# A change to a kernel

A Trainium2 kernel in raw Bass. Each change is traced through the code before it is run; then its result is given, and at the end why.

## The inputs

From the reference program:

~~~python
D_MODEL = 2048
BATCH = 1
SEQ = 256
DEPTH = 1
DEC_BATCH = 8
DEC_SEQ = 8
PAST_LEN = 2048
PAGE_SIZE = 128
HEAD_DIM = 128
CONV_WIDTH = (D_MODEL * 3) // 8
POOL_WIDTH = D_MODEL // 4
CHUNK_WIDTH = D_MODEL - CONV_WIDTH - POOL_WIDTH
CONV_K = 3
CHUNK = 128
N_CHUNK_HEADS = CHUNK_WIDTH // HEAD_DIM
POOL_WINDOWS = (2, 4, 8, 16)
N_POOL_GROUPS = len(POOL_WINDOWS)
POOL_GROUP_DIM = POOL_WIDTH // N_POOL_GROUPS
POOL_BUF = max(POOL_WINDOWS) - 1
IN_WIDTH = 3 * CONV_WIDTH + 2 * CHUNK_WIDTH + POOL_WIDTH
N_EXPERT_GROUPS = 4
EXPERTS_PER_GROUP = 4
N_EXPERTS = N_EXPERT_GROUPS * EXPERTS_PER_GROUP
TOP_K_EXPERT = 2
D_EXPERT = D_MODEL // 4
ALPHA = (2 * DEPTH) ** 0.25
BETA = (8 * DEPTH) ** -0.25
LN_EPS = 1e-5
kernel_name = "hybrid_conv_chunkmlp_pool_hmoe_step"
_drawn_inputs = setup_inputs
def setup_inputs(seed: int = 0) -> dict:
    key = jax.random.key(seed)
    ks = jax.random.split(key, 26)
    f = jnp.float32
    nrm = lambda k, s: jax.random.normal(k, s, f)
    return {
        "x_prompt": nrm(ks[0], (BATCH, SEQ, D_MODEL)),
        "x_sample": nrm(ks[1], (DEC_BATCH, DEC_SEQ, D_MODEL)),
        "state_conv": nrm(ks[2], (DEPTH, DEC_BATCH, CONV_K - 1, CONV_WIDTH)),
        "state_pool": nrm(ks[3], (DEPTH, DEC_BATCH, POOL_BUF, POOL_WIDTH)),
        "w_in": nrm(ks[4], (DEPTH, D_MODEL, IN_WIDTH)) * D_MODEL ** -0.5,
        "conv_w": nrm(ks[5], (DEPTH, CONV_K, CONV_WIDTH)) * CONV_K ** -0.5,
        "sgu_ln_g": 1.0 + 0.1 * nrm(ks[6], (DEPTH, CHUNK_WIDTH)),
        "sgu_ln_b": 0.01 * nrm(ks[7], (DEPTH, CHUNK_WIDTH)),
        "sgu_w": nrm(ks[8], (DEPTH, N_CHUNK_HEADS, CHUNK, CHUNK)) * CHUNK ** -0.5,
        "sgu_b": 1.0 + 0.1 * nrm(ks[9], (DEPTH, N_CHUNK_HEADS, CHUNK)),
        "pool_w": nrm(ks[10], (DEPTH, N_POOL_GROUPS, POOL_GROUP_DIM, POOL_GROUP_DIM)) * POOL_GROUP_DIM ** -0.5,
        "pool_scale": 1.0 + 0.1 * nrm(ks[11], (DEPTH, POOL_WIDTH)),
        "w_out": nrm(ks[12], (DEPTH, D_MODEL, D_MODEL)) * (D_MODEL ** -0.5 * BETA),
        "ln1_g": 1.0 + 0.1 * nrm(ks[13], (DEPTH, D_MODEL)),
        "ln1_b": 0.01 * nrm(ks[14], (DEPTH, D_MODEL)),
        "router_group_w": nrm(ks[15], (DEPTH, D_MODEL, N_EXPERT_GROUPS)) * D_MODEL ** -0.5,
        "router_group_b": 0.01 * nrm(ks[16], (DEPTH, N_EXPERT_GROUPS)),
        "router_expert_w": nrm(ks[17], (DEPTH, D_MODEL, N_EXPERTS)) * D_MODEL ** -0.5,
        "router_expert_b": 0.01 * nrm(ks[18], (DEPTH, N_EXPERTS)),
        "expert_w_gate": nrm(ks[19], (DEPTH, N_EXPERTS, D_MODEL, D_EXPERT)) * D_MODEL ** -0.5,
        "expert_w_up": nrm(ks[20], (DEPTH, N_EXPERTS, D_MODEL, D_EXPERT)) * D_MODEL ** -0.5,
        "expert_w_down": nrm(ks[21], (DEPTH, N_EXPERTS, D_EXPERT, D_MODEL)) * (D_EXPERT ** -0.5 * BETA),
        "ln2_g": 1.0 + 0.1 * nrm(ks[22], (DEPTH, D_MODEL)),
        "ln2_b": 0.01 * nrm(ks[23], (DEPTH, D_MODEL)),
    }
def setup_inputs(seed=0):
    import zlib
    import numpy as np
    out = dict(_drawn_inputs(seed))
    spreads = {}
    factors = {'sgu_ln_b': 5.804,
     'ln1_b': 3.563,
     'router_group_b': 8.0,
     'router_expert_b': 14.886,
     'ln2_b': 5.779}
    for name, (base, spread) in spreads.items():
        noise = np.random.default_rng([zlib.crc32(name.encode()), seed]).standard_normal(out[name].shape)
        drawn = base * np.exp(spread * noise) if base else spread * noise
        out[name] = __import__('jax').numpy.asarray(drawn.astype(out[name].dtype))
    for name, factor in factors.items():
        out[name] = (out[name] * factor).astype(out[name].dtype)
    return out
~~~

## The kernel

This version passes the check below. Parts that the changes do not touch are left out, as marked.

~~~python
import concourse.bass as bass
from concourse import mybir
FP32 = mybir.dt.float32
F32R = mybir.dt.float32r
INT32 = mybir.dt.int32
ALU = mybir.AluOpType
ACT = mybir.ActivationFunctionType
AXX = mybir.AxisListType.X
P = 128
ALPHA = 2 ** 0.25
EPS = 1e-5
class Tally:
    def __init__(self, sem):
        self.sem, self.value, self.base, self.per = sem, 0, 0, None
    def inc(self, instruction):
        instruction.then_inc(self.sem, 1)
        self.value = self.value + 1
        self.base += 1
        return self.value
    def enter(self, turn, per):
        self.start, self.per = self.base, per
        self.value = self.base + turn * per
    def leave(self, turns):
        assert self.base - self.start == self.per, (self.base - self.start, self.per)
        self.base = self.value = self.start + self.per * turns
def hybrid_trunk_kernel(nc, x_prompt, x_sample, state_conv, state_pool, w_in, conv_w, sgu_ln_g,
# ... lines 27 to 30 left out
    D = x_prompt.shape[2]
    SEQ = x_prompt.shape[1]
    NB, NT = x_sample.shape[0:2]
    NTOK = SEQ + NB * NT
    TILES = [(0, P), (P, P), (SEQ, NTOK - SEQ)]
    KT = D // P
    CONV = state_conv.shape[3]
    POOL = state_pool.shape[3]
    CHW = D - CONV - POOL
    CT, HT, PT = CONV // P, CHW // P, POOL // P
# ... lines 41 to 45 left out
    GW = 2 * P
    CK = 8
    CH = CK * GW
    RING = 3
    G_P, G_V, G_U, G_H, G_C, G_B, G_O = 0, 2, 5, 8, 11, 14, 17
    G_END = G_O + D // GW
    CHUNKS1 = 2 * G_END
    TB0 = 6
# ... lines 54 to 57 left out
    USE = {name: n for n, name in enumerate(uses)}
    USE_O = len(uses)
    C = 64
    HD = D // 2
    HK = KT // 2
# ... lines 63 to 72 left out
    KB = 1024
    base = (nc.sbuf_base + 63) // 64 * 64
    def at(name, offset, shape, dt=FP32):
        return nc.alloc_sbuf_tensor_at(name, shape, dt, offset=base + offset, align_bytes=4)
    RAW0 = 0
    RING_HI = RAW0 + 24 * KB
# ... lines 79 to 81 left out
    XA = T0 + 24 * KB
    XT_B = KT * NTOK * 4
    YT_HI0, YT_LO0 = XA + 2 * XT_B, XA + 3 * XT_B
    MISC = XA + 4 * XT_B + 6 * KB
    raw = [at(f"raw{s}", RAW0 + s * 8 * KB, [P, CH]) for s in range(3)]
    slot_at = [EARLY0, EARLY0 + 16 * KB, T0 + 32 * KB, T0, T0 + 16 * KB, RAW0 + 16 * KB, RAW0 + 32 * KB,
               YT_HI0 + 22 * KB, TOK0, RAW0, XA + 24 * KB]
    gu_w = [at(f"gu_w{s}", slot_at[s], [P, 2, CH]) for s in range(FIRST)]
    down_w = [at(f"down_w{s}", slot_at[s], [P, 2, D]) for s in range(FIRST)]
    aln_g = at("aln_g", RAW0, [P, D])
    aln_b = at("aln_b", RAW0 + 8 * KB, [P, D])
    xg = [at("xg0", MISC - 8 * KB, [P, D]), at("xg1", TOK0 + 16 * KB, [P, D])]
    w_hi = [at(f"w_hi{s}", RING_HI + s * 8 * KB, [P, CH], F32R) for s in range(RING)]
    w_lo = [at(f"w_lo{s}", RAW0 + s * 8 * KB, [P, CH], F32R) for s in range(RING)]
# ... lines 96 to 103 stand in the diff
    zext = at("zext", T0, [P, CT, ZW])
    convt = at("convt", T0 + CT * ZW * 4, [P, CT, NTOK])
    PX0 = T0 + CT * ZW * 4 + CT * ROW
    pext = at("pext", PX0, [P, PT, PW])
# ... lines 108 to 120 left out
    spool_nat = at("spool_nat", YT_HI0 + 12 * ROW, [NB * PBUF, POOL])
    poolw = at("poolw", YT_HI0 + 12 * ROW + POOL * 4, [P, PT, P])
    vT = at("vT", YT_HI0 + 6 * ROW, [P, HT, NTOK])
    pdiff = at("pdiff", YT_LO0, [P, PT, NTOK])
    pnew = at("pnew", YT_LO0 + 4 * ROW, [P, PT, NB * NT])
    mixu = at("mixu", YT_LO0, [P, HT, NTOK])
    sg_g = at("sg_g", YT_LO0 + 6 * ROW, [P, CHW])
    sg_b = at("sg_b", YT_LO0 + 6 * ROW + CHW * 4, [P, CHW])
    z_out = at("z_out", PX0, [2 + 2 * NB, CONV])
# ... lines 130 to 136 stand in the diff
    ln_lo = at("ln_lo", LATE + 14 * KB, [16, 512], F32R)
    ln_hi = at("ln_hi", LATE + 12 * KB, [16, 512], F32R)
    tmp = at("tmp", MISC, [P, PT, NTOK])
    CO = MISC + PT * ROW
    ident = at("ident", CO, [P, P])
    before = at("before", CO + 512, [P, P])
# ... lines 143 to 147 left out
    vmv = at("vmv", CO + 2352, [P, 3, 2])
# ... lines 149 to 152 left out
    xstats = at("xstats", MISC, [P, 3, 8, 6])
# ... lines 154 to 224 left out
    ps = nc.alloc_psum_tensor("ps", [P, 8, 512], FP32)
    S = nc.alloc_semaphore
    act_step = S("act_step")
    raw_full = [S(f"raw_full{s}") for s in range(3)]
    unit_full = [S(f"unit_full{s}") for s in range(FIRST)]
    ring_used = S("ring_used")
    hi_ready, lo_ready = S("hi_ready"), S("lo_ready")
    first_half = S("first_half")
    w_used = S("w_used")
# ... lines 234 to 239 left out
    tb_full = [S(f"tb_full{b}") for b in range(2)]
    tb_free = [S(f"tb_free{b}") for b in range(2)]
    x_full, xhi_ready, xlo_ready = S("x_full"), S("xhi_ready"), S("xlo_ready")
    pair_free = [S(f"pair_free{k}") for k in range(3)]
    dve_step = S("dve_step")
    yhi_ready, ylo_ready = S("yhi_ready"), S("ylo_ready")
    diff_ready, z_ready = S("diff_ready"), S("z_ready")
# ... lines 247 to 252 stand in the diff
    gb_nat_in = S("gb_nat_in")
    rw_ready, sums_ready, both_made = S("rw_ready"), S("sums_ready"), S("both_made")
    norm_ready = S("norm_ready")
    zT_full, zT_ready = S("zT_full"), S("zT_ready")
# ... lines 257 to 284 left out
    def tb(n):
        return n % 2, n // 2 + 1
    def wait_read(eng, *names):
        for name in names:
            b, full = tb(USE[name])
            eng.wait_ge(tb_free[b], full)
    def wait_group_read(eng, g):
        eng.wait_ge(pair_free[g % 3], g // 3 + 1)
    win_v = w_in[0].rearrange("(p t) n -> p t n", t=KT)
# ... lines 294 to 300 stand in the diff
    def small_inputs(sp):
        sp.dma_start(par_nat[0:3 * CT, :], conv_w[0].rearrange("k (j p) -> (k j) p", p=P))\
           .then_inc(par_in, 16)
        sp.dma_start(par_nat[3 * CT:3 * CT + PT, :], pool_scale[0].rearrange("(j p) -> j p", p=P))\
# ... lines 305 to 338 left out
    def sp_program(sp):
        def load_x(i):
            m = TILES[i][1]
            sp.dma_start(tok[0:m, i, :], x_tiles[i]).then_inc(x_in[i], 16)
# ... lines 343 to 345 left out
        for c in range(2 * G_O):
            if c == 3:
                small_inputs(sp)
            if c >= RING:
                sp.wait_ge(w_used, c - RING + 1)
            g, h = c // 2, c % 2
            col = COL_P + GW * g if g < G_V else COL_V - CONV * ((g - G_V) // 3) + GW * ((g - G_V) % 3)
            sp.dma_start(raw[c % 3][:, :].rearrange("p (t n) -> p t n", t=CK),
                         win_v[:, CK * h:CK * h + CK, col:col + GW]).then_inc(raw_full[c % 3], 16)
            if c in (12, 16, 20, 24):
                load_half(sp, (c - 12) // 8, (c - 12) // 4 % 2)
# ... lines 357 to 365 stand in the diff
                if o == 6:
                    sp.wait_ge(ylo_ready, 7)
                    sp.wait_ge(small_out, 16 * (4 + NB))
                load_half(sp, 2 + (o - 4) // 2, o % 2)
    def pool_program(pool):
        pool.memset(ident[:, :], 0.0).then_inc(pool_const, 1)
# ... lines 372 to 383 left out
        pool.affine_select(out=ws_nat[:, :, :], in_=ws_nat[:, :, :], compare_op=ALU.is_ge, fill=0.0,
                           base=0, pattern=[[0, HT], [-1, P]], channel_multiplier=1)\
            .then_inc(pool_const, 1)
# ... lines 387 to 400 stand in the diff
            wl = w_lo[k][:, :].rearrange("p (t n) -> p t n", t=CK)
            for t in range(CK):
                kt = CK * halves[n] + t
                for f in range(2):
                    out = ps[:, 2 * pair + f, 0:NTOK]
                    col = slice(P * f, P * (f + 1))
                    pe.matmul(out, wh[:, t, col], hi[:, kt, :], start=(n == 0 and t == 0), stop=False)
                    pe.matmul(out, wh[:, t, col], lo[:, kt, :], start=False, stop=False)
                    last = pe.matmul(out, wl[:, t, col], hi[:, kt, :], start=False,
                                     stop=(n == 1 and t == CK - 1))
                if t == CK - 1:
                    last.then_inc(w_used, 1)
                if between:
                    between(CK * n + t)
    def first_products(pe):
        hi, lo = xT_hi, xT_lo
        pe.wait_ge(xlo_ready, 12)
        for n in range(2):
            wh = w_hi[n][:, :].rearrange("p (t n) -> p t n", t=CK)
            wl = w_lo[n][:, :].rearrange("p (t n) -> p t n", t=CK)
# ... lines 421 to 424 left out
            for t in range(CK):
# ... lines 426 to 428 left out
                for f in range(2):
                    out, col = ps[:, f, 0:NTOK], slice(P * f, P * (f + 1))
                    pe.matmul(out, wh[:, t, col], hi[:, kt, :], start=(n == 0 and t == 0), stop=False)
                    pe.matmul(out, wh[:, t, col], lo[:, kt, :], start=False, stop=False)
            pe.wait_ge(lo_ready, n + 1)
            for t in range(CK):
                kt = CK * n + t
                for f in range(2):
                    out, col = ps[:, f, 0:NTOK], slice(P * f, P * (f + 1))
                    last = pe.matmul(out, wl[:, t, col], hi[:, kt, :], start=False,
                                     stop=(n == 1 and t == CK - 1))
            last.then_inc(w_used, 1)
    def pe_mixer(pe):
        def bank_of(n, add=0):
            b, full = tb(n)
            if n >= 2:
                pe.wait_ge(tb_free[b], full - 1 + add)
            return b, ps[:, TB0 + b, :]
        pe.wait_ge(pool_const, 6)
        for i, (t0, m) in enumerate(TILES):
            pe.wait_ge(x_in[i], 16)
            for q in range(4):
                n = 4 * i + q
                if n >= 8:
                    pe.wait_ge(xlo_ready, n - 7)
                for t in range(4):
# ... lines 455 to 461 stand in the diff
        b, bank = bank_of(USE["par"])
        n = 3 * CT + PT
        pe.transpose(bank[:, 0:n], par_nat[:, :], ident[0:n, 0:n]).then_inc(tb_full[b], 1)
        pe.wait_ge(state_in, 32)
        b, bank = bank_of(USE["spool"])
        for j in range(PT):
            last = pe.transpose(bank[:, P * j:P * j + NB * PBUF], spool_nat[:, P * j:P * (j + 1)],
                                ident[0:NB * PBUF, 0:NB * PBUF])
        last.then_inc(tb_full[b], 1)
        b, bank = bank_of(USE["sconv"])
# ... lines 472 to 474 left out
        last.then_inc(tb_full[b], 1)
        group_products(pe, 2, X, (0, 1))
        pe.wait_ge(diff_ready, 1)
        for j in range(PT):
            b, bank = bank_of(USE[f"pool{j}"])
            pe.matmul(bank[:, 0:NTOK], poolw[:, j, :], pdiff[:, j, :], start=True, stop=True)\
              .then_inc(tb_full[b], 1)
        b, bank = bank_of(USE["pout0"])
# ... lines 483 to 485 left out
        last.then_inc(tb_full[b], 1)
        b, bank = bank_of(USE["pout1"])
        for j in range(PT):
            last = pe.transpose(bank[0:64, P * j:P * (j + 1)], pnew[:, j, :], ident[:, :])
        last.then_inc(tb_full[b], 1)
        group_products(pe, 3, X, (0, 1))
        pe.wait_ge(pool_const, 11)
        for n, heads in enumerate((range(0, 4), range(4, HT))):
# ... lines 494 to 496 left out
            last.then_inc(tb_full[b], 1)
        b, bank = bank_of(USE["wsb"])
        for h in range(HT):
            last = pe.transpose(bank[0:64, 64 * h:64 * (h + 1)], wsb_nat[:, h, :], ident[0:64, 0:64])
        last.then_inc(tb_full[b], 1)
# ... lines 502 to 504 left out
        for i, (t0, m) in enumerate(TILES):
            for q, heads in enumerate((range(0, 4), range(4, HT))):
# ... lines 507 to 510 left out
                last.then_inc(tb_full[b], 1)
        group_products(pe, 6, X, (0, 1))
        def mix_head(h):
# ... lines 514 to 517 left out
            pe.matmul(bank[:, SEQ:NTOK], vtok[0:64, 2, head], wsbT[:, h, :], start=True, stop=True)\
              .then_inc(tb_full[b], 1)
# ... lines 520 to 524 left out
        group_products(pe, 7, X, (0, 1), between=heads_between)
        with pe.Fori(0, 3) as s:
            for i in range(3):
                group_products(pe, G_H + i, X, (0, 1), s, 3)
        pe.wait_ge(z_ready, 1)
        for n, tiles in enumerate((range(0, 4), range(4, CT))):
            b, bank = bank_of(USE[f"z{n}"])
            for j in tiles:
# ... lines 533 to 563 stand in the diff
        if c >= RING:
            act.wait_ge(w_used, c - RING + 1 + turn * per)
        act.activation(w_hi[k][:, :], raw[k][:, :], ACT.Copy).then_inc(hi_ready, 1)
    def split_lo(dve, c, turn=0, per=0):
        k = c % 3
        if c == 0:
            dve.wait_ge(first_half, 1)
        dve.wait_ge(hi_ready, c + 1 + turn * per)
# ... lines 572 to 580 stand in the diff
        def copy_use(name, out, in_of):
            b, full = tb(USE[name])
            act.wait_ge(tb_full[b], full)
            act.activation(out, in_of(ps[:, TB0 + b, :]), ACT.Copy).then_inc(tb_free[b], 1)
        def copy_group(g, out):
            pair = g % 3
            act.wait_ge(w_used, 2 * g + 2)
# ... lines 588 to 594 stand in the diff
                act.wait_ge(x_full, n + 1)
                act.activation(xT_hi[:, 4 * q:4 * q + 4, t0:t0 + m],
                               ps[:, n % 8, :].rearrange("p (t c) -> p t c", t=4)[:, :, 0:m],
                               ACT.Copy).then_inc(xhi_ready, 1)
        act.wait_ge(raw_full[0], 16)
        act.activation(w_hi[0][:, 0:CH // 2], raw[0][:, 0:CH // 2], ACT.Copy).then_inc(first_half, 1)
        act.activation(w_hi[0][:, CH // 2:CH], raw[0][:, CH // 2:CH], ACT.Copy).then_inc(hi_ready, 1)
        def sample_new(g2, width, hist):
            return g2.rearrange("p j (b t) -> p j b t", b=NB)[:, :, :, hist:hist + NT]
        for g in range(G_O + 1):
            if g > 0:
                split_hi(act, 2 * g)
            if g == 2:
                copy_use("par", parT[:, :], lambda bank: bank[:, 0:3 * CT + PT])
                for j in range(PT):
                    b, full = tb(USE["spool"])
                    act.wait_ge(tb_full[b], full)
                    out = pext[:, j, PBUF + SEQ:PW].rearrange("p (b t) -> p b t", b=NB)
                    act.activation(out[:, :, 0:PBUF],
                                   ps[:, TB0 + b, P * j:P * j + NB * PBUF].rearrange("p (b t) -> p b t", b=NB),
                                   ACT.Copy).then_inc(tb_free[b] if j == PT - 1 else act_step, 1)
# ... lines 616 to 621 left out
            if g in (1, 2):
                k = g - 1
                act.wait_ge(w_used, 2 * k + 2)
                if k == 0:
                    act.wait_ge(dve_step, 1)
                bank2 = ps[:, 2 * k:2 * k + 2, :]
# ... lines 628 to 631 left out
                for f in range(2):
# ... lines 633 to 636 left out
                    last.then_inc(pair_free[k] if f else act_step, 1)
# ... lines 638 to 678 left out
            if g == 17:
                wait_group_read(act, g - 1)
                y_hi(4, 2)
                copy_use("z0", z_out[:, 0:4 * P], lambda bank: bank[0:2 + 2 * NB, :])
                copy_use("z1", z_out[:, 4 * P:CONV], lambda bank: bank[0:2 + 2 * NB, 0:CONV - 4 * P])
                wait_read(act, "z0", "z1")
                act.dma_start(new_conv_prompt[0, 0], z_out[0:2, :]).then_inc(small_out, 16)
                act.dma_start(new_conv_sample[0].rearrange("b r c -> (b r) c"), z_out[2:2 + 2 * NB, :])\
                   .then_inc(small_out, 16)
                act.dma_start(rg_nat[:, :, :], rg_w[0].rearrange("(p t) n -> p t n", t=KT)).then_inc(rw_in, 16)
# ... lines 689 to 722 stand in the diff
        link(dve.memset(pext[:, :, :], 0.0))
        link(dve.memset(vmv[:, :, :], 1.0))
        dve.wait_ge(pool_const, 9)
        link(dve.reciprocal(rcount[:, :], rcount[:, :]))
        for i, (t0, m) in enumerate(TILES):
# ... lines 728 to 739 left out
        for g in range(G_O + 2):
            if g > 0:
                split_lo(dve, 2 * g)
            if g == 3:
                wait_read(dve, "par")
                for j in range(PT):
                    b, full = tb(USE[f"pool{j}"])
                    dve.wait_ge(tb_full[b], full)
                    dve.tensor_scalar(tmp[:, j, :], ps[:, TB0 + b, 0:NTOK],
                                      parT[:, 3 * CT + j:3 * CT + j + 1], None, ALU.mult)\
                       .then_inc(tb_free[b], 1)
# ... lines 751 to 783 left out
            if g == 6:
# ... lines 785 to 793 left out
                for i, (t0, m) in enumerate(TILES):
# ... lines 795 to 797 left out
                    dve.scalar_tensor_tensor(out=vtok[0:m, i, :], in0=vtok[0:m, i, :],
                                             scalar=vrstd[0:m, i:i + 1], in1=sg_b[0:m, :],
                                             op0=ALU.mult, op1=ALU.add).then_inc(vn_ready, 1)
            if g == 7:
                dve.wait_ge(bias_in, 16)
                for h in range(HT):
                    b, full = tb(USE[f"mix{h}"])
                    dve.wait_ge(tb_full[b], full)
# ... lines 806 to 808 left out
                    dve.tensor_tensor(new(mixu[:, h, :]), new(ps[:, TB0 + b, 0:NTOK]),
                                      sgu_bias[:, h:h + 1, 0:NT].to_broadcast([P, NB, NT]), ALU.add)\
                       .then_inc(tb_free[b], 1)
            if g in (7, 8, 9):
                k, pair = g - 7, (g - 2) % 3
                if k == 0:
                    dve.wait_ge(dve_step, steps.value)
                wait_read(dve, f"mix{2 * k}", f"mix{2 * k + 1}")
                dve.wait_ge(w_used, 2 * (g - 2) + 2)
                dve.tensor_tensor(tmp[:, 0:2, :], ps[:, 2 * pair:2 * pair + 2, 0:NTOK],
                                  mixu[:, 2 * k:2 * k + 2, :], ALU.mult).then_inc(pair_free[pair], 1)
# ... lines 820 to 827 left out
            if g in (13, 14, 15):
                k, pair = g - 13, (g - 2) % 3
                wait_group_read(dve, G_H + k)
                dve.wait_ge(w_used, 2 * (g - 2) + 2)
                two = slice(2 * k, 2 * k + 2)
# ... lines 833 to 840 left out
                last.then_inc(pair_free[pair], 1)
# ... lines 842 to 850 left out
            if g == 15:
                link(dve.tensor_copy(zlast[:, :, 0:2], zext[:, :, SEQ:SEQ + 2]))
                for r in range(2):
                    last = dve.tensor_copy(
                        zlast[:, :, 2:].rearrange("p j (b r) -> p j b r", b=NB)[:, :, :, r],
                        zext[:, :, 2 + SEQ:ZW].rearrange("p j (b t) -> p j b t", b=NB)[:, :, :, NT + r])
# ... lines 857 to 859 left out
            for k in {16: (0,), 17: (1, 2)}.get(g, ()):
                src = G_B + k
                pair = src % 3
                dve.wait_ge(w_used, 2 * src + 2)
# ... lines 864 to 897 stand in the diff
        dve.tensor_reduce(fold[:, :], ident[:, :].rearrange("p (j n) -> p n j", j=RQ)[:, 0:NR, :],
                          AXX, ALU.add).then_inc(rw_ready, 1)
        for k, to in enumerate((rw, rwb)):
            part = gb_nat[:, k, :].unsqueeze(2)
            for col, n, w in ((0, NG, rg_nat), (NG, NE, re_nat)):
                last = dve.tensor_tensor(to[:, :, col:col + n], w[:, :, :], part.to_broadcast([P, KT, n]), ALU.mult)
                if k == 0:
                    last.then_inc(rw_ready, 1)
                else:
                    steps.inc(last)
        dve.wait_ge(dve_step, steps.value)
        dve.wait_ge(rw_ready, 4)
        for k, w in enumerate((rw, rwb)):
            dve.tensor_reduce(sums[:, k, :], w[:, :, 0:NR].rearrange("p t n -> p n t"), AXX, ALU.add)\
# ... lines 912 to 922 stand in the diff
        dve.scalar_tensor_tensor(out=norm_bias[:, :], in0=vmv[:, :, 0], scalar=-1.0, in1=vrstd[:, :],
                                 op0=ALU.mult, op1=ALU.mult).then_inc(norm_ready, 1)
        dve.wait_ge(norm_ready, 1)
        return steps, link
    y_tiles = [y_prompt[0, 0:P, :], y_prompt[0, P:SEQ, :], y_sample.rearrange("b t d -> (b t) d")]
    ACC, Y, GU, MS, COUNTS, INFO = 0, 4, 6, 7, 4, 5
# ... lines 929 to 934 left out
    def sp_experts(sp):
        sp.wait_ge(w_used, CHUNKS1)
        order = [EARLY, EARLY + 1, SLOTS, EARLY + 2, SLOTS + 1, SLOTS - 1] + list(range(FIRST, len(ORDER)))
        for i in order:
# ... lines 939 to 945 stand in the diff
            if i == SLOTS + 1:
                sp.wait_ge(raw_made, 1)
            if i >= FIRST:
# ... lines 949 to 960 left out
    def pool_experts(pool):
        pool.wait_ge(ylo_ready, 7)
        for k, src in enumerate((ln1_g, ln1_b)):
            pool.dma_start(gb_nat[:, k, :], src[0].rearrange("(p t) -> p t", t=KT)).then_inc(gb_nat_in, 16)
# ... lines 965 to 972 left out
        pool.wait_ge(w_used, CHUNKS1)
        pool.memset(lgT[:, NTOK:3 * P], 0.0).then_inc(lgT_pad, 1)
# ... lines 975 to 977 left out
        def gather(g):
            pool.wait_ge(xg_zero, g % 2 + 1)
            pool.wait_ge(rows_ready, g + 1)
            pool.indirect_dma_start(
                out=xg[g % 2][:, :], out_offset=None, in_=z_dram,
                in_offset=bass.IndirectOffsetOnAxis(ap=row[g][:, 0:1], axis=0),
                bounds_check=NTOK - 1, oob_is_err=False).then_inc(gathered, 16)
        def scatter(g):
            pool.wait_ge(z_normed, g + 1)
            pool.indirect_dma_start(
                out=y_prompt[0], out_offset=bass.IndirectOffsetOnAxis(ap=row[g][:, 0:1], axis=0),
                in_=xg[g % 2][:, :], in_offset=None,
                bounds_check=SEQ - 1, oob_is_err=False).then_inc(out_done, 16)
            pool.indirect_dma_start(
                out=y_tiles[2], out_offset=bass.IndirectOffsetOnAxis(ap=sample_row[g][:, 0:1], axis=0),
                in_=xg[g % 2][:, :], in_offset=None,
                bounds_check=NTOK - SEQ - 1, oob_is_err=False).then_inc(out_done, 16)
# ... lines 995 to 998 left out
        for n, src in enumerate((ln1_g, ln1_b, ln2_g, ln2_b)):
            pool.dma_start(ln_nat[4 * n:4 * n + 4, :], src[0].rearrange("(q c) -> q c", q=4)).then_inc(ln_nat_in, 16)
        for g in range(NG):
            scatter(g)
            if g + 2 < NG:
# ... lines 1004 to 1012 stand in the diff
                if n >= 8:
                    pe.wait_ge(zT_ready, n - 7)
                for t in range(4):
                    last = pe.transpose(ps[:, n % 8, P * t:P * t + m], tok[0:m, i, 4 * q + t::KT],
                                        ident[0:m, 0:m])
# ... lines 1018 to 1046 left out
        for i, (t0, m) in enumerate(TILES):
# ... lines 1048 to 1052 left out
        for i, (t0, m) in enumerate(TILES):
# ... lines 1054 to 1056 left out
    def pe_experts(pe):
# ... lines 1058 to 1062 left out
        def fill(e, j):
# ... lines 1064 to 1070 left out
            for c in range(4):
                col = HD * (j // 2) + 4 * (j % 2) + c
# ... lines 1073 to 1145 left out
        def down(e, between=None):
# ... lines 1147 to 1149 left out
            for u in range(2):
# ... lines 1151 to 1154 left out
                for q in range(2):
                    for n in range(2):
                        f = 2 * u + n
                        for side in range(2):
                            col = HD * side + 512 * q
# ... lines 1160 to 1204 left out
    def act_router(act):
        def turn(n):
            i, q = divmod(n, 4)
            t0, m = TILES[i]
# ... lines 1209 to 1218 left out
        act.copy(lgT[:, 0:NTOK], ps[:, 5, 0:NTOK]).then_inc(lgT_ready, 1)
        act.wait_ge(gexp_in, 1)
        act.activation(expd[:, :, :], expd[:, :, :], ACT.Exp).then_inc(gexp_out, 1)
    def act_experts(act):
# ... lines 1223 to 1235 left out
        def results(e, turned):
# ... lines 1237 to 1249 left out
            else:
                act.copy(y_sb[:, :].rearrange("p (b c) -> p b c", b=2), ps[:, Y:Y + 2, :]).then_inc(y_ready, 1)
# ... lines 1252 to 1254 left out
        def copy_spread(e, j):
            n = SPREAD[e, j]
            to, col = (aln_g, aln_b, lng, lnb)[n // 2], 1024 * (n % 2)
            act.wait_ge(ln_made, n + 1)
            act.activation(to[:, col:col + 1024].rearrange("p (b c) -> p b c", b=2), ps[:, Y:Y + 2, :], ACT.Copy,
                           scale=ALPHA if n < 4 else 1.0).then_inc(ln_spread, 1)
        act.activation(one_of[:, :], ident[0:16, 0:16], ACT.Copy).then_inc(one_of_ready, 1)
        for j in range(FILLS):
            evict_fill(0, j)
        for e in range(NE):
# ... lines 1265 to 1278 left out
            if e == 2:
                act.wait_ge(ln_nat_in, 16 * 4)
                act.activation(ln_hi[:, :], ln_nat[:, :], ACT.Copy).then_inc(ln_hi_ready, 1)
# ... lines 1282 to 1286 left out
    def dve_router(dve, steps, link):
        def tt(out, a, b, op):
            link(dve.tensor_tensor(out, a, b, op))
        def rows(g):
            dve.tensor_scalar(row[g][:, :], ps[:, INFO, 0:1], BIG, None, ALU.add).then_inc(rows_ready, 1)
# ... lines 1292 to 1315 left out
        dve.scalar_tensor_tensor(out=group_of, in0=not_first[:, :, :], scalar=0.0, in1=is_most[:, :, :],
                                 op0=ALU.is_equal, op1=ALU.mult).then_inc(group_ready, 1)
# ... lines 1318 to 1321 left out
        dve.tensor_tensor(expd4, rows4, most_of[:, :].unsqueeze(2).to_broadcast([P, 3 * LG, 4]),
                          ALU.subtract).then_inc(gexp_in, 1)
# ... lines 1324 to 1329 left out
        link(dve.scalar_tensor_tensor(out=group_rank[:, :, :], in0=ranks[:, :, 0:NG], scalar=1.0,
                                      in1=group_of, op0=ALU.add, op1=ALU.mult))
# ... lines 1332 to 1343 left out
        dve.tensor_tensor(by(mask), by(chosen[:, :, :]), group_of.unsqueeze(3).to_broadcast([P, 3, NG, EG]),
                          ALU.mult).then_inc(member_ready, 1)
# ... lines 1346 to 1361 left out
        dve.wait_ge(dve_step, steps.value)
        link(dve.tensor_tensor(rest[:, :, :], count, ahead[:, :, :], ALU.subtract))
        tt(by(ahead[:, :, :]), by(ahead[:, :, :]), group_rank[:, :, :].unsqueeze(3).to_broadcast(E4), ALU.subtract)
        link(dve.scalar_tensor_tensor(out=ahead[:, :, :], in0=ahead[:, :, :], scalar=1.0, in1=rest[:, :, :],
                                      op0=ALU.add, op1=ALU.subtract))
# ... lines 1367 to 1371 left out
        dve.tensor_scalar(row_no[:, :], token[:, 0:1], BIG + 1.0, None, ALU.add).then_inc(group0_ready, 1)
        return rows
    def dve_experts(dve, steps, link, rows):
# ... lines 1375 to 1381 left out
        def pick(g):
# ... lines 1383 to 1386 left out
            dve.scalar_tensor_tensor(out=order[:, :, :], in0=slots[:, :].unsqueeze(1).to_broadcast([P, EG, P]),
                                     scalar=row_no[:, 0:1],
                                     in1=told[:, g, 1:1 + EG].unsqueeze(2).to_broadcast([P, EG, P]),
                                     op0=ALU.subtract, op1=ALU.is_equal).then_inc(order_ready, 1)
# ... lines 1391 to 1396 left out
        def normalise(g):
            x = xg[g % 2]
            dve.wait_ge(gathered, 16 * g + 16)
            for h in range(2):
                half = slice(HD * h, HD * (h + 1))
                dve.tensor_scalar(x[:, half], x[:, half], told[:, g, 1 + 2 * EG:2 + 2 * EG],
                                  told[:, g, 2 + 2 * EG:3 + 2 * EG], ALU.mult, ALU.add).then_inc(xn_ready, 1)
        def residual_rows(g):
# ... lines 1405 to 1411 left out
            else:
                dve.tensor_tensor(x[:, :], x[:, :], aln_b[:, :], ALU.add).then_inc(rows_scaled, 1)
        def finish(g):
# ... lines 1415 to 1425 left out
            else:
                dve.wait_ge(acc_full, g + 1)
                for b in range(4):
                    col = slice(512 * b, 512 * (b + 1))
# ... lines 1430 to 1482 left out
    def overflow(eng, general, first=None):
# ... lines 1484 to 1490 left out
        for i, (t0, m) in enumerate(TILES):
# ... lines 1492 to 1505 left out
        for i, (t0, m) in enumerate(TILES):
# ... lines 1507 to 1509 left out
    def pe_general(pe):
        pe.wait_ge(all_x1, 3)
        for i, (t0, m) in enumerate(TILES):
            for q in range(4):
# ... lines 1514 to 1516 left out
                for t in range(4):
                    kt = 4 * q + t
                    col = HD * (kt // HK) + kt % HK
# ... lines 1520 to 1549 left out
        for i, (t0, m) in enumerate(TILES):
# ... lines 1551 to 1565 left out
    def dve_general(dve):
        steps = Tally(all_step)
        def link(instruction):
            dve.wait_ge(all_step, steps.inc(instruction))
# ... lines 1570 to 1572 left out
        for i, (t0, m) in enumerate(TILES):
# ... lines 1574 to 1590 left out
        for i, (t0, m) in enumerate(TILES):
# ... lines 1592 to 1598 left out
        for i, (t0, m) in enumerate(TILES):
# ... lines 1600 to 1604 left out
    with nc.Block() as block:
# ... lines 1606 to 1627 left out
        def _(dve):
            steps, link = dve_mixer(dve)
            rows = dve_router(dve, steps, link)
# ... lines 1631 to 1636 left out
def kernel(**inputs):
# ... lines 1638 to 1650 left out
    depth, _, rows, conv = inputs["state_conv"].shape
# ... lines 1652 to 1660 left out
~~~

## The check

Each version is built for the chip and then run in the instruction-level simulator with its race detector on. The run must end, and the outputs must be finite and agree with the reference within bounds. A version can fail by a data race, a semaphore race, a deadlock, NaN or inf, wrong values, a read of memory that it has not written, or a refusal by the build. The simulator fills memory that was never written with NaN and refuses most reads of bytes that still belong to an earlier tile.

## Change 1, to the kernel above

~~~diff
--- before.py
+++ after.py
@@ -96,8 +96,9 @@
     tok = at("tok", TOK0, [P, 3, D])
     xT_hi = at("xT_hi", XA, [P, KT, NTOK], F32R)
     xT_lo = at("xT_lo", XA + XT_B, [P, KT, NTOK], F32R)
-    yT_hi = at("yT_hi", YT_HI0, [P, KT, NTOK], F32R)
-    yT_lo = at("yT_lo", YT_LO0, [P, KT, NTOK], F32R)
+    yT = at("yT", YT_HI0, [P, KT, 2 * NTOK], F32R)
+    PLACE = (0, 1, 2, 8, 9, 10, 3, 4, 5, 11, 12, 13, 6, 7, 14, 15)
+    LO_S, LO_P = NTOK, 2 * NTOK - SEQ
     ROW = NTOK * 4
     ZW = 2 + SEQ + NB * (2 + NT)
     PW = PBUF + SEQ + NB * (PBUF + NT)
@@ -130,7 +131,6 @@
     p_out2 = at("p_out2", T0 + 9216 + PT * P * 4, [64, PT * P])
     par_nat = at("par_nat", PX1 + CT * (2 * NB + 2 + 2 * NB) * 4, [3 * CT + PT, P])
     LATE = XA + 24 * KB
-    mixT = [at(f"mixT{s}", LATE + s * 2 * ROW, [P, 2, NTOK]) for s in range(3)]
     lng = at("lng", LATE, [P, D])
     lnb = at("lnb", LATE + 8 * KB, [P, D])
     ln_nat = at("ln_nat", LATE + 14 * KB, [16, 512])
@@ -247,6 +247,7 @@
     var_ready, std_ready, vn_ready = S("var_ready"), S("std_ready"), S("vn_ready")
     gb_in = S("gb_in")
     small_out = S("small_out")
+    rows_made, rows_summed = S("rows_made"), S("rows_summed")
     copy_out = S("copy_out")
     sp_turns = S("sp_turns")
     rw_in = S("rw_in")
@@ -294,7 +295,14 @@
     wout_v = w_out[0].rearrange("(j p) n -> p j n", p=P)
     COL_P, COL_V = 3 * CONV + 2 * CHW, 3 * CONV + CHW
     x_tiles = [x_prompt[0, 0:P, :], x_prompt[0, P:SEQ, :], x_sample.rearrange("b t d -> (b t) d")]
-    HALF_O = (1, 0)
+    QUARTERS = (2, 3, 0, 1)
+    TO = 4
+    CO_W = CH // TO
+    QO = D // CO_W
+    ROW_BANKS = ((4, 5, 6), (0, 1, 7), (2, 3, 6), (4, 5, 7))
+    def two_of(first):
+        a, b = PLACE[first], PLACE[first + 1]
+        return slice(a, b + 1, b - a)
     def wait_alone(eng, sem, value, turns):
         eng.wait_ge(sem, value)
         eng.sem_inc(turns, 1)
@@ -357,9 +365,9 @@
         for o in range(16):
             c = 2 * G_O + o
             sp.wait_ge(w_used, c - RING + 1)
-            h, col = HALF_O[o % 2], GW * (o // 2)
-            sp.dma_start(raw[c % 3][:, :].rearrange("p (t n) -> p t n", t=CK),
-                         wout_v[:, CK * h:CK * h + CK, col:col + GW]).then_inc(raw_full[c % 3], 16)
+            kq, col = QUARTERS[o % 4], CO_W * (o // 4)
+            sp.dma_start(raw[c % 3][:, :].rearrange("p (t n) -> p t n", t=TO),
+                         wout_v[:, TO * kq:TO * kq + TO, col:col + CO_W]).then_inc(raw_full[c % 3], 16)
             if 4 <= o < 10:
                 if o == 4:
                     sp.wait_ge(w_used, 2 * G_O)
@@ -387,14 +395,12 @@
         pool.affine_select(out=wsb_nat[:, :, :], in_=wsb_nat[:, :, :], compare_op=ALU.is_ge,
                            fill=0.0, base=0, pattern=[[0, HT], [-1, NB * NT]],
                            channel_multiplier=1).then_inc(pool_const, 1)
-    def group_products(pe, g, acts, halves, turn=0, turns_at=0, wait_half=None, between=None):
+    def group_products(pe, g, acts, halves, turn=0, turns_at=0, between=None):
         hi, lo = acts
         pair = g % 3
         if g >= 3:
             pe.wait_ge(pair_free[pair], g // 3 + turn * (turns_at // 3))
         for n in range(2):
-            if n and wait_half:
-                pe.wait_ge(*wait_half)
             k = (2 * g + n) % 3
             pe.wait_ge(lo_ready, 2 * g + n + 1 + turn * (2 * turns_at))
             wh = w_hi[k][:, :].rearrange("p (t n) -> p t n", t=CK)
@@ -455,7 +461,7 @@
                     last = pe.transpose(ps[:, n % 8, P * t:P * t + m], tok[0:m, i, 4 * q + t::KT],
                                         ident[0:m, 0:m])
                 last.then_inc(x_full, 1)
-        X, Y = (xT_hi, xT_lo), (yT_hi, yT_lo)
+        X = (xT_hi, xT_lo)
         first_products(pe)
         group_products(pe, 1, X, (0, 1))
         pe.wait_ge(par_in, 16 * 3)
@@ -533,31 +539,40 @@
                 last = pe.transpose(bank[0:2 + 2 * NB, P * (j % 4):P * (j % 4) + P], zlast[:, j, :],
                                     ident[:, :])
             last.then_inc(tb_full[b], 1)
-        def out_tokens(k, turn=0):
-            wait = pair_free[(G_O + k) % 3], (G_O + k) // 3 + 1 + turn
-            pe.wait_ge(*wait)
-            buf = mixT[k % 3]
-            n = USE_O + 2 * k
-            b, bank = bank_of(n, 3 * turn)
-            b2, bank2 = bank_of(n + 1, 3 * turn)
+        wait_read(pe, "z0", "z1")
+        for q in range(QO):
+            out_rows(pe, q)
+    def out_rows(pe, q):
+        if q == 0:
+            wait_group_read(pe, G_B)
+        elif q == 1:
+            wait_group_read(pe, G_B + 1)
+        elif q == 2:
+            wait_group_read(pe, G_B + 2)
+        if q >= 2:
+            pe.wait_ge(rows_summed, 3 * (q - 1))
+        for n, kq in enumerate(QUARTERS):
+            c = 2 * G_O + 4 * q + n
+            if q == 0:
+                pe.wait_ge(ylo_ready, 4 if n < 2 else 7)
+            pe.wait_ge(lo_ready, c + 1)
+            wh = w_hi[c % 3][:, :].rearrange("p (t n) -> p t n", t=TO)
+            wl = w_lo[c % 3][:, :].rearrange("p (t n) -> p t n", t=TO)
             for i in range(2):
-                for f in range(2):
-                    last = pe.transpose(bank[:, GW * i + P * f:GW * i + P * (f + 1)],
-                                        buf[:, f, P * i:P * (i + 1)], ident[:, :])
-            last.then_inc(tb_full[b], 1)
-            b, bank = b2, bank2
-            for f in range(2):
-                last = pe.transpose(bank[0:64, P * f:P * (f + 1)], buf[:, f, SEQ:NTOK], ident[:, :])
-            last.then_inc(tb_full[b], 1)
-        pe.wait_ge(ylo_ready, 4)
-        group_products(pe, G_O, Y, HALF_O, wait_half=(ylo_ready, 7))
-        with pe.Fori(0, 2) as s:
-            for i in range(3):
-                group_products(pe, G_O + 1 + i, Y, HALF_O, s, 3)
-                out_tokens(i, s)
-        group_products(pe, G_END - 1, Y, HALF_O)
-        out_tokens(6)
-        out_tokens(7)
+                out, rows = ps[:, ROW_BANKS[q][i], :], slice(P * i, P * (i + 1))
+                for t in range(TO):
+                    y = yT[:, PLACE[TO * kq + t], :]
+                    lo = slice(LO_P + P * i, LO_P + P * (i + 1))
+                    pe.matmul(out, y[:, rows], wh[:, t, :], start=(n == 0 and t == 0), stop=False)
+                    pe.matmul(out, y[:, lo], wh[:, t, :], start=False, stop=False)
+                    last = pe.matmul(out, y[:, rows], wl[:, t, :], start=False, stop=(n == 3 and t == TO - 1))
+                if n == 3:
+                    last.then_inc(rows_made, 1)
+            for t in range(TO):
+                out, both_parts = ps[:, ROW_BANKS[q][2], :], yT[:, PLACE[TO * kq + t], SEQ:LO_P]
+                pe.matmul(out, both_parts, wh[:, t, :], start=(n == 0 and t == 0), stop=False)
+                last = pe.matmul(out, both_parts, wl[:, t, :], start=False, stop=(n == 3 and t == TO - 1))
+            last.then_inc(w_used, 1)
     def split_hi(act, c, turn=0, per=0):
         k = c % 3
         act.wait_ge(raw_full[k], 16 * (c // 3 + 1) + turn * (16 * per // 3))
@@ -572,9 +587,7 @@
         dve.tensor_tensor(w_lo[k][:, :], raw[k][:, :], w_hi[k][:, :].bitcast(FP32), ALU.subtract)\
            .then_inc(lo_ready, 1)
     def store_z(eng, k, cols):
-        for n in (USE_O + 2 * (k - 1), USE_O + 2 * (k - 1) + 1):
-            b, full = tb(n)
-            eng.wait_ge(tb_free[b], full)
+        eng.wait_ge(rows_summed, 3 * k)
         for i, (t0, m) in enumerate(TILES):
             eng.dma_start(z_dram[t0:t0 + m, cols], tok[0:m, i, cols]).then_inc(z_stored, 16)
     def act_mixer(act):
@@ -588,7 +601,9 @@
             act.activation(out, ps[:, 2 * pair:2 * pair + 2, 0:NTOK], ACT.Copy)\
                .then_inc(pair_free[pair], 1)
         def y_hi(first, n):
-            act.activation(yT_hi[:, first:first + n, :], tmp[:, 0:n, :], ACT.Copy).then_inc(yhi_ready, 1)
+            for k in range(0, n, 2):
+                last = act.activation(yT[:, two_of(first + k), 0:NTOK], tmp[:, k:k + 2, :], ACT.Copy)
+            last.then_inc(yhi_ready, 1)
         for i, (t0, m) in enumerate(TILES):
             for q in range(4):
                 n = 4 * i + q
@@ -689,34 +704,25 @@
                 act.dma_start(re_nat[:, :, :], re_w[0].rearrange("(p t) n -> p t n", t=KT)).then_inc(rw_in, 16)
                 act.dma_start(rbias[:, 0:NG], rg_b[0:1, :]).then_inc(rw_in, 16)
                 act.dma_start(rbias[:, NG:NG + NE], re_b[0:1, :]).then_inc(rw_in, 16)
-        def copy_out_group(k, turn=0):
-            g = G_O + k
-            pair = g % 3
-            act.wait_ge(w_used, 2 * g + 2 + 6 * turn)
-            if k >= 3 or not isinstance(turn, int):
-                b, full = tb(USE_O + 2 * k + 1)
-                act.wait_ge(tb_full[b], full - 3 + 3 * turn)
-            act.activation(mixT[k % 3][:, :, :], ps[:, 2 * pair:2 * pair + 2, 0:NTOK], ACT.Copy)\
-               .then_inc(pair_free[pair], 1)
-        with act.Fori(0, 2) as s:
-            for i in range(3):
-                split_hi(act, 2 * (G_O + 1 + i), s, 6)
-                split_hi(act, 2 * (G_O + 1 + i) + 1, s, 6)
-                copy_out_group(i, s)
-        split_hi(act, 2 * G_END - 2)
-        split_hi(act, 2 * G_END - 1)
-        copy_out_group(6)
-        store_z(act, 6, slice(0, 6 * GW))
-        copy_out_group(7)
+        for c in range(2 * G_O + 2, CHUNKS1 - 1):
+            split_hi(act, c)
+        store_z(act, 3, slice(0, 3 * CO_W))
+        split_hi(act, CHUNKS1 - 1)
     def dve_mixer(dve):
         steps = Tally(dve_step)
         def link(instruction):
             dve.wait_ge(dve_step, steps.inc(instruction))
         def y_lo(first, n, count):
             dve.wait_ge(yhi_ready, count)
-            dve.tensor_tensor(yT_lo[:, first:first + n, :], tmp[:, 0:n, :],
-                              yT_hi[:, first:first + n, :].bitcast(FP32), ALU.subtract)\
-               .then_inc(ylo_ready, 1)
+            for k in range(0, n, 2):
+                two = two_of(first + k)
+                steps.inc(dve.tensor_tensor(yT[:, two, LO_P:2 * NTOK], tmp[:, k:k + 2, 0:SEQ],
+                                            yT[:, two, 0:SEQ].bitcast(FP32), ALU.subtract))
+                last = dve.tensor_tensor(yT[:, two, LO_S:LO_P], tmp[:, k:k + 2, SEQ:NTOK],
+                                         yT[:, two, SEQ:NTOK].bitcast(FP32), ALU.subtract)
+                if k < n - 2:
+                    steps.inc(last)
+            last.then_inc(ylo_ready, 1)
             dve.wait_ge(ylo_ready, count)
         def norm_scale():
             dve.tensor_scalar(vstd[:, :], vmv[:, :, 1], EPS, None, ALU.add).then_inc(var_ready, 1)
@@ -864,34 +870,27 @@
                 dve.tensor_tensor(tmp[:, 0:2, :], ps[:, 2 * pair:2 * pair + 2, 0:NTOK],
                                   convt[:, 2 * k:2 * k + 2, :], ALU.mult).then_inc(pair_free[pair], 1)
                 y_lo(2 * k, 2, 5 + k)
-        def residual(k, turn=0):
-            n = USE_O + 2 * k
-            col = slice(GW * k, GW * (k + 1)) if isinstance(turn, int) else \
-                bass.ds(turn * (3 * GW) + GW * k, GW)
-            b, full = tb(n)
-            dve.wait_ge(tb_full[b], full + 3 * turn)
-            dve.scalar_tensor_tensor(out=tok[:, 0:2, col], in0=tok[:, 0:2, col], scalar=ALPHA,
-                                     in1=ps[:, TB0 + b, :].rearrange("p (i c) -> p i c", i=2),
-                                     op0=ALU.mult, op1=ALU.add).then_inc(tb_free[b], 1)
-            b2, full2 = tb(n + 1)
-            dve.wait_ge(tb_full[b2], full2 + 3 * turn)
-            dve.scalar_tensor_tensor(out=tok[0:64, 2, col], in0=tok[0:64, 2, col], scalar=ALPHA,
-                                     in1=ps[0:64, TB0 + b2, 0:GW], op0=ALU.mult, op1=ALU.add)\
-               .then_inc(tb_free[b2], 1)
-            dve.wait_ge(tb_free[b], full + 3 * turn)
-            dve.wait_ge(tb_free[b2], full2 + 3 * turn)
-            kk = k if isinstance(turn, int) else 3 * turn + k
-            for i, (t0, m) in enumerate(TILES):
-                out = xstats[0:m, i, bass.ds(kk, 1), :].rearrange("p a b -> p (a b)") \
-                    if not isinstance(turn, int) else xstats[0:m, i, kk, :]
-                steps.inc(dve.bn_stats(out, tok[0:m, i, col]))
-        with dve.Fori(0, 2) as s:
-            steps.enter(s, 9)
-            for i in range(3):
-                split_lo(dve, 2 * (G_O + 2 + i), s, 6)
-                split_lo(dve, 2 * (G_O + 2 + i) + 1, s, 6)
-                residual(i, s)
-        steps.leave(2)
+        def residual(q):
+            col = slice(CO_W * q, CO_W * (q + 1))
+            for i in range(2):
+                dve.wait_ge(rows_made, 2 * q + i + 1)
+                dve.scalar_tensor_tensor(out=tok[:, i, col], in0=tok[:, i, col], scalar=ALPHA,
+                                         in1=ps[:, ROW_BANKS[q][i], :], op0=ALU.mult, op1=ALU.add)\
+                   .then_inc(rows_summed, 1)
+                dve.wait_ge(rows_summed, 3 * q + i + 1)
+                steps.inc(dve.bn_stats(xstats[:, i, q, :], tok[:, i, col]))
+            dve.wait_ge(w_used, 2 * G_O + 4 * (q + 1))
+            bank = ROW_BANKS[q][2]
+            link(dve.scalar_tensor_tensor(out=tok[0:64, 2, col], in0=tok[0:64, 2, col], scalar=ALPHA,
+                                          in1=ps[0:64, bank, :], op0=ALU.mult, op1=ALU.add))
+            dve.tensor_tensor(tok[0:64, 2, col], tok[0:64, 2, col], ps[64:128, bank, :], ALU.add)\
+               .then_inc(rows_summed, 1)
+            dve.wait_ge(rows_summed, 3 * q + 3)
+            steps.inc(dve.bn_stats(xstats[0:64, 2, q, :], tok[0:64, 2, col]))
+        for c in range(2 * G_O + 4, CHUNKS1):
+            split_lo(dve, c)
+            if (c - 2 * G_O) % 4 == 1:
+                residual((c - 2 * G_O) // 4 - 1)
         dve.wait_ge(rw_in, 16 * 4)
         dve.wait_ge(gb_nat_in, 16 * 4)
         dve.memset(rw[:, :, NR:RP], 0.0).then_inc(rw_ready, 1)
@@ -912,11 +911,10 @@
                .then_inc(sums_ready, 1)
         dve.wait_ge(pool_const, 14)
         steps.inc(dve.tensor_copy(facts[:, :, :, 0], token[:, :].unsqueeze(2).to_broadcast([P, 3, NG])))
-        residual(6)
-        residual(7)
+        residual(QO - 1)
         dve.wait_ge(dve_step, steps.value)
         for i, (t0, m) in enumerate(TILES):
-            link(dve.bn_aggr(vmv[0:m, i, :], xstats[0:m, i, :, :].rearrange("p a b -> p (a b)")))
+            link(dve.bn_aggr(vmv[0:m, i, :], xstats[0:m, i, 0:QO, :].rearrange("p a b -> p (a b)")))
         norm_scale()
         dve.wait_ge(std_ready, 2)
         link(dve.reciprocal(vrstd[:, :], vrstd[:, :]))
@@ -939,7 +937,7 @@
             e, u = ORDER[i]
             s = slot(i)
             if i == SLOTS:
-                store_z(sp, 8, slice(6 * GW, 8 * GW))
+                store_z(sp, 4, slice(3 * CO_W, 4 * CO_W))
             if i == SLOTS - 1:
                 sp.wait_ge(z_stored, 16 * 6)
                 sp.wait_ge(zT_full, 12)
@@ -1004,9 +1002,7 @@
                 pool.wait_ge(out_done, 32 * (g + 1))
                 gather(g + 2)
     def pe_router(pe):
-        for n in (USE_O + 2 * 7, USE_O + 2 * 7 + 1):
-            b, full = tb(n)
-            pe.wait_ge(tb_free[b], full)
+        pe.wait_ge(rows_summed, 3 * QO)
         for i, (t0, m) in enumerate(TILES):
             for q in range(4):
                 n = 4 * i + q
~~~

### Trace

1. Hunks in order.
 - `yT_hi`/`yT_lo` become one `yT` [P, 16, 640] at YT_HI0, with `PLACE`, `LO_S` = 320 and `LO_P` = 384.
 - `mixT` goes.
 - Semaphores `rows_made` and `rows_summed` arrive.
 - `HALF_O` gives way to `QUARTERS`, TO = 4, CO_W = 512, QO = 4, `ROW_BANKS` and `two_of`.
 - The SP w_out loads take [P, 4, 512].
 - `group_products` loses `wait_half`.
 - `out_rows` replaces the output groups and `out_tokens`.
 - `store_z` waits on `rows_summed`.
 - `y_hi`/`y_lo` write pairs.
 - The ACT and DVE Fori loops become Python loops with `residual(q)`.
 - `bn_aggr` reads 4 statistics, and `pe_router` waits 3 * QO.

2. Bytes of `yT`. XT_B = 16·320·4 = 20480, so `yT` is 40960 bytes, exactly the two old tensors. A place is 2560 bytes.
 - Pool tiles 12..15 sit in places 6, 7, 14, 15: 15360..20480 and 35840..40960. The old hi and lo of 12..15 covered the same bytes.
 - Chunk tiles 6..11 sit in 3, 4, 5, 11, 12, 13: 7680..15360 and 28160..35840, again the old set.
 - Conv tiles sit in 0, 1, 2, 8, 9, 10: 0..7680 and 20480..28160, the old set.

 Each phase therefore covers what it covered before, but ACT's hi now reaches bytes that DVE's lo used to take first.

3. Does ACT overwrite something live? In the chunk phase, place 11 (28160..30720) lies on `sg_g` (28160..31232), and places 12 and 13 reach `sg_b`. Their last use is the `vn_ready` step at g == 6. The PE mix reads `vtok`, DVE waits `tb_full` of mix before its product, and ACT's `y_hi` follows that product. In the conv phase, places 8..10 lie on `mixu`, last read at g = 9, well before the g = 16 product. In the pool phase, lo lands on `spool_nat` and `poolw` (15360..19456). The PE reads of `poolw` end before DVE's `wait_ge(tb_full[b], full)` for pool3. The orders hold. Other tenants in the left-out lines cannot be judged.

4. `two_of`, run by hand: first 0 gives slice(0,2,1); 2 gives slice(2,9,6) = 2, 8; 4 gives 9, 10; 6 gives 3, 4; 8 gives slice(5,12,6) = 5, 11; 10 gives 12, 13; 12 gives 6, 7; 14 gives 14, 15. Each has two entries, matching `tmp[:, k:k + 2, :]`. Columns are hi 0..320, sample lo 320..384, prompt lo 384..640 from `tmp[..., 0:SEQ]`. `LO_P + P * i` reads 384 and 512, both written.

5. `y_hi` with n = 4 increments only after the second activation. Can DVE see `yhi_ready` while the first is unfinished? The Trainium skill's PSUM page calls the ScalarE queue strict FIFO and says attached updates fire on completion, so the increment stands behind both writes. Other ACT code here puts `act_step` on such early instructions, and no printed line waits on `act_step`. A small doubt remains.

6. Weights. SP has c = 34 + o, kq = QUARTERS[o % 4], column 512·(o // 4). PE has c = 34 + 4q + n, the same kq, and kt = 4·kq + t. For o = 0 these are kt 8..11 at column 0; for o = 6 kt 0..3 at column 512; for o = 15 kt 4..7 at column 1536. For q = 0, n < 2 covers kt 8..15, which `ylo_ready` 4 (pool and three chunk pairs) supplies; n >= 2 waits for 7. Later q inherit that.

7. Matmul shapes. The stationary operand is 128 token columns and the moving one 512, so the output is one whole bank. `both_parts` is columns 256..384: sample hi then sample lo. Rows 0..63 get hi·(wh+wl) and rows 64..127 get lo·(wh+wl). Their sum is the product plus a tiny lo·lo term. Each bank starts once, at n == 0 and t == 0, so no second group clears it.

8. Banks. q0 uses 4, 5, 6. Group 14 is pair 2 (banks 4, 5), waited by `wait_group_read(pe, G_B)`, and banks 6 and 7 by `wait_read(pe, "z0", "z1")`. q1 uses 0, 1, 7, after group 15. q2 uses 2, 3, 6, after group 16 and `rows_summed` 3. q3 uses 4, 5, 7, after `rows_summed` 6. While DVE reads q1's 0, 1, 7, PE may write only 2, 3, 6; while it reads q2's 2, 3, 6, PE writes 4, 5, 7. No bank is shared.

9. Residual counts. `rows_made` gets 2 per q, waited as 2q+1 and 2q+2. The third bank waits `w_used` 34 + 4(q+1): 38, 42, 46, 50, and each chunk increments once after its last matmul. `rows_summed` gets 3 per q; the waits 3q+1, 3q+2 and 3q+3 match, and only DVE increments it.

10. Progress. ACT runs g up to 17 (chunk 35), then c = 36..48, `store_z`, then 49. DVE ends g = 18 with chunk 37, then runs 38..49 with residual(0) after 39, (1) after 43, (2) after 47.
 - Start: chunk 37 needs `w_used` 35, that is PE chunk 34. PE needs the z copies, which ACT makes after `y_hi(4, 2)`, and that needs only DVE's group 16 product, with `w_used` 34 already reached.
 - Middle: split 45 needs `w_used` 43; PE chunk 42 needs `rows_summed` 3, already given. residual(1) needs chunk 41, with lo ready.
 - End: split 49 waits for ACT's `rows_summed` 9, from residual(2), which needs `w_used` 46 and lo 46, both available. PE chunk 46 needs `rows_summed` 6.
 - SP at o == 6 waits `ylo_ready` 7 after issuing chunk 40; DVE reaches 7 at g = 17.

 No cycle.

11. DVE operands. The added `tensor_tensor` reads tok at partition 0 and `ps[64:128, bank, :]`, writing partition 0. That is one SBUF and one PSUM tensor input. The different-quadrant warning on the Trainium skill's VectorE page concerns two SBUF inputs, so it does not apply. A PSUM start at 64 with 64 partitions stays in range. `link` orders the preceding update of tok.

12. Statistics. `bn_stats` takes 512 elements into `xstats[..., q, :]`, q = 0..3, and `bn_aggr` reads exactly 0:QO. `xstats` aliases `tmp`, whose last ACT reader is covered by `yhi_ready` 7 and last DVE reader by `ylo_ready` 7.

13. Stores. `store_z(act, 3, 0:1536)` waits 9 and `store_z(sp, 4, 1536:2048)` waits 12. Each posts 3 × 16, so `z_stored` 96 still holds. `pe_router` waits 12, which frees every bank and finishes tok.

14. Tally. The added `steps.inc` calls shift `dve_step`, but the only fixed wait printed is ACT's value 1; the others use `steps.value`. No printed line after the diff names `mixT`, `HALF_O` or `yT_hi`.

15. Weighing. No fault was found. The riskiest new access is PE's reuse of banks 6, 4, 5 and 7, closed by `pe.wait_ge(rows_summed, 3 * (q - 1))`. Lesser risks are the activation without an increment in `y_hi` and the partition-shifted PSUM read. The forecast is that it passes.

Verdict before the run: it passes the check (chance of passing: 82 in 100).

### Result

The version passed the check. It also gave the right result on a Trainium2 chip.

## Why change 1 passed

A near version deadlocked:

~~~text
DeadlockException: Deadlock detected!
simulate(): machine quiescent with 43 timeline(s) still parked — deadlock:
  core 0 I-1003: parked on SemWait { wait: SyncWait { sync_type: semaphore, id: 149, ant_name: Some("rows_summed"), wait_mode: sem_ge_imm, wait_value: Some(9), wait_reg: None }, receive_overhead_ns: 4 }
  core 0 I-334: parked on SemWait { wait: SyncWait { sync_type: semaphore, id: 119, ant_name: Some("w_used"), wait_mode: sem_ge_imm, wait_value: Some(50), wait_reg: None }, receive_overhead_ns: 0 }
[cut]
~~~

From that version to this one:

~~~diff
--- before.py
+++ after.py
@@ -890,6 +890,6 @@
         for c in range(2 * G_O + 4, CHUNKS1):
             split_lo(dve, c)
-            if c % 4 == (2 * G_O + 5) % 4 and c > 2 * G_O + 5:
-                residual((c - 2 * G_O - 5) // 4 - 1 + 0)
+            if (c - 2 * G_O) % 4 == 1:
+                residual((c - 2 * G_O) // 4 - 1)
         dve.wait_ge(rw_in, 16 * 4)
         dve.wait_ge(gb_nat_in, 16 * 4)
~~~

The easiest place to break is the issue order on the Vector queue. `for c in range(2 * G_O + 4, CHUNKS1)` runs c = 38..49, and `if (c - 2 * G_O) % 4 == 1` fires at 39, 43 and 47, giving `residual(0)`, `residual(1)` and `residual(2)`. Each posts three `rows_summed`, so 9 is reached before `split_lo(dve, 49)`. ScalarE needs that: `store_z(act, 3, ...)` waits for 9 and stands before `split_hi(act, CHUNKS1 - 1)`.

The near version tests `c > 2 * G_O + 5`, so it fires only at 43 and 47, with arguments (4 // 4 - 1) = 0 and (8 // 4 - 1) = 1. `residual(2)` is never issued, and `rows_summed` stops at 6. PE's own waits (3 and 6) still pass. ScalarE parks at 9, as the message says for I-1003 (likely that `store_z` wait). The hi part of chunk 49 is then never made, `split_lo` of 49 waits for `hi_ready` 50, PE waits for `lo_ready` 50, and `w_used` stays at 49. I-334, parked on `w_used` 50, is likely a `wait_ge(w_used, CHUNKS1)` of a later phase.

The deciding rule, that each queue issues in order and a wait needs its increments to come first, follows from the code and the message.

The trace in hindsight. The forecast was right. Step 10 decided it: it ties `store_z`'s 9 to `residual(2)` after chunk 47 and before split 49, the chain that the near version cuts.

Step 8 is false where it says "PE may write only 2, 3, 6" while DVE reads q1's banks. DVE may read bank 0 from `rows_made` 3 on, while PE still writes q1's own banks 1 and 7. The same holds within q2: bank 2 may be read while 3 and 6 are written. These are different banks, so the conclusion stands.

Step 5 left a doubt over the activation without its own increment; the passing run and the chip result showed no fault from it. Step 3 rested on left-out lines for other tenants of those bytes.

To carry over. When unrolled work is interleaved by a modulo test, list every trip that fires and its argument, then compare the total increments with each wait, especially one that stands ahead of the same queue's last producer step.
